# A change to a kernel

A Trainium2 kernel in Tile. Each change is traced through the code before it is run; then its result is given, and at the end why.

## The inputs

From the reference program:

~~~python
D_MODEL = 1024
BATCH = 1
SEQ = 512
DEPTH = 2
MEM_LEN = 256
GRID_W = 64
CHUNK = 128
Q_BLOCK = 128
EPS = 1e-6
GM_GROUPS = 4
GM_GROUP_DIM = 128
GM_WIDTH = GM_GROUPS * GM_GROUP_DIM
HEAD_DIM = 64
N_Q_HEADS = 8
N_KV_HEADS = 2
Q_PER_KV = N_Q_HEADS // N_KV_HEADS
ATT_WIDTH = N_Q_HEADS * HEAD_DIM
KV_WIDTH = N_KV_HEADS * HEAD_DIM
ROPE_THETA = 10000.0
MIX_WIDTH = GM_WIDTH + ATT_WIDTH
IN_WIDTH = 2 * GM_WIDTH + ATT_WIDTH + 2 * KV_WIDTH
SPLITS = (GM_WIDTH, 2 * GM_WIDTH, 2 * GM_WIDTH + ATT_WIDTH, 2 * GM_WIDTH + ATT_WIDTH + KV_WIDTH)
X_HEADS = 4
X_HEAD_DIM = D_MODEL // X_HEADS
N_EXPERTS = 16
EC_FACTOR = 2
EXPERT_FF = 1024
kernel_name = 'hybrid_gmlp_gqa_ec_encoder'
_drawn_inputs = setup_inputs
def setup_inputs(seed: int = 0) -> dict:
    key = jax.random.key(seed)
    ks = jax.random.split(key, 24)
    def nrm(k, shape, scale):
        return jax.random.normal(k, shape, jnp.float32) * scale
    def gain(k, shape):
        return 1.0 + 0.05 * jax.random.normal(k, shape, jnp.float32)
    L, D = DEPTH, D_MODEL
    return {
        'x': nrm(ks[0], (BATCH, SEQ, D), 1.0),
        'mem': nrm(ks[1], (BATCH, MEM_LEN, D), 1.0),
        'mix_norm_g': gain(ks[2], (L, D)),
        'w_in': nrm(ks[3], (L, D, IN_WIDTH), D ** -0.5),
        'gm_v_norm_g': gain(ks[4], (L, GM_WIDTH)),
        'gm_w_s': nrm(ks[5], (L, GM_GROUPS, CHUNK, CHUNK), CHUNK ** -0.5),
        'gm_b_s': gain(ks[6], (L, GM_GROUPS, CHUNK)),
        'q_norm_g': gain(ks[7], (L, HEAD_DIM)),
        'k_norm_g': gain(ks[8], (L, HEAD_DIM)),
        'branch_norm_g': gain(ks[9], (L, 2, GM_WIDTH)),
        'w_out': nrm(ks[10], (L, MIX_WIDTH, D), MIX_WIDTH ** -0.5),
        'xattn_norm_g': gain(ks[11], (L, D)),
        'mem_norm_g': gain(ks[12], (D,)),
        'xattn_w_q': nrm(ks[13], (L, D, D), D ** -0.5),
        'xattn_w_kv': nrm(ks[14], (L, D, 2 * D), D ** -0.5),
        'xattn_w_o': nrm(ks[15], (L, D, D), D ** -0.5),
        'ffn_norm_g': gain(ks[16], (L, D)),
        'w_router': nrm(ks[17], (L, D, N_EXPERTS), D ** -0.5),
        'w_gate': nrm(ks[18], (L, N_EXPERTS, D, EXPERT_FF), D ** -0.5),
        'w_up': nrm(ks[19], (L, N_EXPERTS, D, EXPERT_FF), D ** -0.5),
        'w_down': nrm(ks[20], (L, N_EXPERTS, EXPERT_FF, D), EXPERT_FF ** -0.5),
        'final_norm_g': gain(ks[21], (D,)),
    }
def setup_inputs(seed=0):
    import zlib
    import numpy as np
    out = dict(_drawn_inputs(seed))
    spreads = {}
    factors = {'xattn_norm_g': 5.971, 'mem_norm_g': 5.861, 'ffn_norm_g': 2.703}
    for name, (base, spread) in spreads.items():
        noise = np.random.default_rng([zlib.crc32(name.encode()), seed]).standard_normal(out[name].shape)
        drawn = base * np.exp(spread * noise) if base else spread * noise
        out[name] = jnp.asarray(drawn.astype(out[name].dtype))
    for name, factor in factors.items():
        out[name] = (out[name] * factor).astype(out[name].dtype)
    return out
~~~

## The kernel

This version passes the check below. Parts that the changes do not touch are left out, as marked.

~~~python
import functools
import itertools
import math
from contextlib import ExitStack
import numpy as np
import concourse.bass as bass
import concourse.mybir as mybir
F32 = mybir.dt.float32
F32R = mybir.dt.float32r
I32 = mybir.dt.int32
BF16 = mybir.dt.bfloat16
AF = mybir.ActivationFunctionType
ALU = mybir.AluOpType
AX = mybir.AxisListType
PSUM = bass.MemoryType.PSUM
P = 128
D = 1024
S = 512
L = 2
M = 256
TT = S // P
KD = D // P
NE = 16
CAP = 64
FF = 1024
NH = 8
EPS = 1e-6
class Pieces:
    def __init__(self, t):
        self.t, self.i = t, 0
    def tile(self, shape, dt, name, tag):
        i, n = self.i, shape[1]
        self.i = (i + n) % self.t.shape[1]
        return self.t[:, i:i + n]
def build(tc, a, out):
# ... lines 36 to 38 left out
    def pool(stack, name, bufs=1, **kw):
        return stack.enter_context(tc.tile_pool(name=name, bufs=bufs, reuse_waits="tile", **kw))
    base = pool(es, "base")
    wk = pool(es, "wk", 2)
    RD, RM = 4, 15
    kvp = pool(es, "kvp", 2, side="right")
    KV_FROM = 3
    ring, spare, loads = [None], [False], [0]
    ps = ent(tc.tile_pool(name="ps", bufs=4, space=PSUM))
    def bank(tag):
        return ps.tile([P, 512], F32, name=tag, tag=tag, bufs=4 if tag == "acc" else 2)
    turn = [0]
    def bank2():
        turn[0] ^= 1
        return bank("ms"[turn[0]])
    def slot(shape, dt, nm):
        loads[0] += 1
        if spare[0] and loads[0] % 8 == 0:
            return kvp.tile(shape, dt, name=nm, tag="k")
        return ring[0].tile(shape, dt, name=nm, tag="w")
    def load(src, b, c):
        t = slot([P, b, c], F32, "w")
        nc.sync.dma_start(t, src)
        return t
    def split_ps(p, hi, lo, col=None):
        if col is None:
            first = nc.scalar.activation(hi, p, AF.Copy)
            nc.vector.tensor_tensor(lo, p, hi.bitcast(F32), op=ALU.subtract)
        else:
            first = nc.scalar.activation(hi, p, AF.Copy, scale=col)
            nc.vector.scalar_tensor_tensor(lo, p, col, hi.bitcast(F32), op0=ALU.mult, op1=ALU.subtract)
        return first
    def mm3(o, lh, ll, rh, rl, start, stop):
        nc.tensor.matmul(o, lh, rh, start=start, stop=False)
        nc.tensor.matmul(o, lh, rl, start=False, stop=False)
        nc.tensor.matmul(o, ll, rh, start=False, stop=stop)
    def sumsq(dst, src, n):
        j = wk.tile([P, 512], BF16, name="junk", bufs=1)
        return nc.scalar.activation(j[:, 0:n], src, AF.Square, accum_out=dst)
    def rstd_from(dst, ssq, n, more=None):
        sh = list(ssq.shape)
        w = max(math.prod(sh[1:]), TT)
        if len(sh) == 2:
            v, t = (wk.tile([P, w], F32, name=nm, tag=f"{nm}{w}")[:, 0:sh[1]] for nm in ("nv", "nt"))
        else:
            v, t = (wk.tile(sh, F32, name=nm, tag=f"{nm}{w}") for nm in ("nv", "nt"))
# ... lines 85 to 101 left out
    def warm(n, after):
        p = bank("acc")
        for _ in range(n):
            nosync(nc.tensor.matmul(p[:, 0:P], ident, ident, start=True, stop=True), after, "fills a wait")
    def x_stats():
        return (wk.tile([P, 2, TT], F32, name="ssq_x", tag="ssq_x"), wk.tile([P, TT], F32, name="r_x", tag="r_x"))
    def half_sumsq(ssq, t, half, src=None):
        return sumsq(ssq[:, half, t:t + 1], (x if src is None else src)[:, t, half * 512:(half + 1) * 512], 512)
    def tsl(t):
        return slice(t * P, (t + 1) * P)
    def nosync(after, before, why):
        tc.add_manual_dep(after.ins, before.ins.name,
                          mybir.DependencyInfo(mybir.DependencyClass.NoSync, mybir.DependencyReason.DATA), reason=why)
    WARM = (12, (2, 1, 1, 1, 1, 1, 1, 1), 4, 3)
    x = base.tile([P, TT, D], F32, name="x")
    xin = a["x"].rearrange("(t p) d -> p t d", p=P)
    nc.sync.dma_start(x[:, 0], xin[:, 0])
    ident = base.tile([P, P], F32, name="ident")
    nc.scalar.dma_start(ident, a["cst"][:, 0:P])
    cols = base.tile([P, 80], F32, name="cols")
    nc.scalar.dma_start(cols, a["cols"])
    rkc = base.tile([P, P + 1], F32, name="rkc")
    earlier, slots = rkc[:, 0:P], rkc[:, P:]
    wrt = base.tile([P, KD, L * NE], F32, name="wrt")
    sel = base.tile([P, L, NE], F32, name="sel")
    ones = base.tile([P, 1], F32, name="ones")
    nc.vector.memset(ones, 1.0)
    ones_b = base.tile([P, 64], BF16, name="ones_b")
    nc.vector.memset(ones_b, 1.0)
    C_MIX, C_XAT, C_FFN, C_BR, C_MEM, C_BS = 0, 16, 32, 48, 64, 72
    def col(base_, l, k):
        return cols[:, base_ + l * 8 + k:base_ + l * 8 + k + 1]
    def x_transposed(hs, t, halves=(0, 1), tag=None):
        for half in halves:
            p = bank(tag) if tag else bank2()
            for kk in range(4):
                k = half * 4 + kk
                nc.tensor.transpose(p[:, tsl(kk)], x[:, t, tsl(k)], ident)
            p3 = p.rearrange("p (k s) -> p k s", k=4)
            last = split_ps(p3, hs[half][0][:, :, tsl(t)], hs[half][1][:, :, tsl(t)])
        return last
    def aT_tiles(aTp):
        return [(aTp.tile([P, 4, S], F32R, name="ah", tag="aT"), aTp.tile([P, 4, S], F32R, name="al", tag="aT"))
                for _ in range(2)]
    def stream(wp, src, c0, width, gain=None):
        kp = 2048 // width
        n = 512 // width
        v = src.rearrange("(k p) c -> p k c", p=P)
        nk = v.shape[1]
        for k0 in range(0, nk, kp):
            wt = load(v[:, k0:k0 + kp, c0:c0 + width], kp, width)
            yield from split_w(wp, wt, k0, gain)
    def split_sb(src, hi, lo, eng):
        nc.scalar.activation(hi, src, AF.Copy)
        eng.tensor_tensor(lo, src, hi.bitcast(F32), op=ALU.subtract)
    def split_w(wp, wt, k0, gain=None, eng=None):
        kp, width = wt.shape[1], wt.shape[2]
        n = 512 // width
        for s0 in range(0, kp, n):
            hi = wp.tile([P, n, width], F32R, name="wh", tag="wh")
            lo = wp.tile([P, n, width], F32R, name="wl", tag="wl")
# ... lines 163 to 168 left out
            yield [(k0 + s0 + i, hi[:, i], lo[:, i]) for i in range(n)]
    def tok_group(wp, tag, aT, src, c0, width, evac, gain=None, post=None, mids=(), by=None, parts=None):
        mids = list(mids)
        banks = [bank(tag) if tag else bank2() for _ in range(TT)]
        nk = src.shape[0] // P
        def mm(part, t):
            for k, wh, wl in part:
                h, lo = aT[k // 4]
                mm3(banks[t][:, 0:width], h[:, k % 4, tsl(t)], lo[:, k % 4, tsl(t)], wh, wl, k == 0, k == nk - 1)
        held = []
        for part in parts or stream(wp, src, c0, width, gain):
            if post is not None and part[-1][0] >= nk - 2 * len(part):
                held += part
                if part[-1][0] < nk - 1:
                    continue
                part = held
                for t in range(TT + 1):
                    if t < TT:
                        mm(part, t)
                        evac(t, banks[t][:, 0:width])
                    if t > 0:
                        post(t - 1)
                return
            for one in part:
                for t in range(TT):
                    mm([one], t)
            if mids:
                for _ in range(-(-len(mids) // ((by or nk - 2) - part[-1][0]))):
                    mids.pop(0)()
        for t in range(TT):
            evac(t, banks[t][:, 0:width])
    mem_src = a["mem"].rearrange("(t p) d -> p t d", p=P)
    def kv_tiles():
        spare[0] = False
        return kvp.tile([P, KD, M], F32, name="KT", tag="k"), kvp.tile([P, 2, D], F32, name="V", tag="k")
    rm = base.tile([P, 2], F32, name="rm")
    def mem_transposed(mem, mTh, mTl, first):
        if first:
            ssm = wk.tile([P, 2, 2], F32, name="ssm")
# ... lines 208 to 221 left out
    def kv_stream(wp, l, q):
        return stream(wp, a["xattn_w_kv"][l], q * 512, 512)
    def k_group(wp, n, mTs, KT, parts):
        ac = [bank("acc") for _ in range(4)]
        for part in parts:
            for k, wh, wl in part:
                for c in range(4):
                    mm3(ac[c][:, 0:M], wh[:, tsl(c)], wl[:, tsl(c)], mTs[0][:, k], mTs[1][:, k], k == 0, k == KD - 1)
        for c in range(4):
            nc.scalar.copy(KT[:, n * 4 + c], ac[c][:, 0:M])
    def v_group(wp, n, mTs, V, parts):
        ac = [bank("acc") for _ in range(2)]
        for part in parts:
            for k, wh, wl in part:
                for c in range(2):
                    mm3(ac[c], mTs[0][:, k, tsl(c)], mTs[1][:, k, tsl(c)], wh, wl, k == 0, k == KD - 1)
        for c in range(2):
            nc.scalar.copy(V[:, c, n * 512:(n + 1) * 512], ac[c])
    class Final:
        def __init__(self):
            (a01, self.r), (b01, _) = x_stats(), x_stats()
            self.ssq = [a01[:, 0], a01[:, 1], b01[:, 0], b01[:, 1]]
            o = [slot([P, 2, D], F32, "o") for _ in range(2)]
            self.o = [o[t // 2][:, t % 2] for t in range(TT)]
        def load_gain(self):
            self.fg = slot([P, D], F32, "fg")
            nc.sync.dma_start(self.fg, a["fg"])
        def added(self, c0, cw, t):
            i = (0, 512, 768).index(c0)
            sumsq(self.ssq[i][:, t:t + 1], x[:, t, c0:c0 + cw], cw)
            if i == 2 and t in (0, TT - 1):
                self.scale(0 if t == 0 else 1, t + 1)
        def scale(self, t0, t1):
            if t0 == 0:
                for t in range(2):
# ... lines 257 to 268 left out
    for l in range(L):
# ... lines 270 to 277 left out
        at = pool(s1, f"at{l}")
        hT = aT_tiles(aTp)
        ssq, rx = x_stats()
# ... lines 281 to 293 left out
        rows = at.tile([P, 768], F32, name="rows")
        nc.sync.dma_start(rows, a["rows"][:, l])
        wsT = at.tile([P, 4, P], F32, name="wsT")
        nc.sync.dma_start(wsT, a["wsT"][:, l * 4:(l + 1) * 4])
        rp = at.tile([P, 2, 2, TT, 64], F32, name="rp")
# ... lines 299 to 307 left out
        qd = at.tile([P, TT, 8, 64], F32, name="qd", tag="qd")
        kd = at.tile([P, TT, 2, 64], F32, name="kd")
        vv = at.tile([P, TT, P], F32, name="vv")
        sq = wk.tile([P, TT, 10], F32, name="sq")
        def qk_in(src, dst, nh, i, t, ssq):
            r = rx[:, t:t + 1]
            s3 = src.rearrange("p (h d) -> p h d", h=nh)
            raw = at.tile([P, 8, 64], F32, name="raw", tag="rj", bufs=3)[:, 0:nh]
            nc.scalar.activation(raw, s3, AF.Copy, scale=r)
            j = at.tile([P, 8, 64], F32, name="rj", tag="rj", bufs=3)[:, 0:nh]
# ... lines 318 to 321 left out
            t1 = at.tile([P, 8, 64], F32, name="rt", tag="rj", bufs=3)[:, 0:nh]
# ... lines 323 to 329 left out
        def kv_evac(t, b):
            qk_in(b[:, 0:P], kd[:, t], 2, 1, t, sq[:, t, 8:10])
            nc.scalar.activation(vv[:, t], b[:, P:M], AF.Copy, scale=rx[:, t:t + 1])
        banks = [bank2() for _ in range(TT)]
        parts = [[], []]
        def kv_mm(half, t):
            if t == 0:
                for part in split_w(wp, kv_w[half], half * 4, gmix):
                    parts[half] += part
            for k, wh, wl in parts[half]:
                h, lo = hT[half]
                mm3(banks[t][:, 0:256], h[:, k % 4, tsl(t)], lo[:, k % 4, tsl(t)], wh, wl, k == 0, k == KD - 1)
# ... lines 342 to 347 left out
        for half, t in seq:
# ... lines 349 to 352 left out
        def pair_transposed(src, h):
            p = bank("m")
            for t in range(TT):
                nc.tensor.transpose(p[:, tsl(t)], src[:, t, h:h + 2].rearrange("p h d -> p (h d)"), ident)
            return p
        HALF = (slice(0, 64), slice(64, P))
        ks = []
        def k_scaled():
            rk = wk.tile([P, TT, 2], F32, name="rk")
            rstd_from(rk, sq[:, :, 8:10], 64)
            nc.vector.tensor_tensor(kd, kd, rk[:, :, :, None].broadcast_to([P, TT, 2, 64]), op=ALU.mult)
        kp = []
        def k_stack(i):
            if i == 0:
                kp.append(pair_transposed(kd, 0))
            p, own, other = kp[0], HALF[i], HALF[1 - i]
            kh = at.tile([P, S], F32R, name="kh", bufs=2)
            kl = at.tile([P, S], F32R, name="kl", bufs=2)
            split_ps(p[own], kh[own], kl[own])
            nc.scalar.activation(kh[other], p[own], AF.Copy)
            nc.vector.tensor_tensor(kl[other], p[own], kh[own].bitcast(F32), op=ALU.subtract)
            ks.append((kh, kl))
        def rest():
            pass
# ... lines 377 to 379 left out
        qsc = wk.tile([P, TT, 8], F32, name="qsc")
        rstd_from(qsc, sq[:, :, 0:8], 64)
        nqsc = wk.tile([P, TT, 8], F32, name="nqsc")
        nc.vector.tensor_scalar(nqsc, qsc, -0.125, None, op0=ALU.mult)
        nc.vector.tensor_scalar(qsc, qsc, 0.125, None, op0=ALU.mult)
        ath = atp.tile([P, 4, S], F32R, name="ath", tag="a2")
        atl = atp.tile([P, 4, S], F32R, name="atl", tag="a2")
        sqs = at.tile([P, S], F32, name="sqs")
        last_exp = [None]
        def q_stack(h):
            p = pair_transposed(qd, h)
            both = []
            for i in range(2):
                own, other = HALF[i], HALF[1 - i]
                qs = at.tile([P, S], F32R, name="qs", bufs=3)
                nc.scalar.activation(qs[own], p[own], AF.Copy)
                nc.vector.tensor_tensor(qs[other], p[own], qs[own].bitcast(F32), op=ALU.subtract)
                both.append(qs)
            return both
        def probs(h, qs, t):
# ... lines 400 to 403 left out
            m = wk.tile([P, 1], F32, name="m", bufs=4)
            nc.vector.tensor_reduce(m, s, axis=AX.X, op=ALU.max)
            nb = wk.tile([P, 1], F32, name="nb", bufs=4)
            nc.vector.tensor_tensor(nb, m, nqsc[:, t, h:h + 1], op=ALU.mult)
            pt = at.tile([P, S], F32, name="P", bufs=7)
            rs = wk.tile([P, 1], F32, name="rs", bufs=4)
            last_exp[0] = nc.scalar.activation(pt, s, AF.Exp, bias=nb, scale=qsc[:, t, h:h + 1], accum_out=rs)
            ri = wk.tile([P, 1], F32, name="ri", bufs=4)
# ... lines 412 to 414 left out
        def p_transposed(Ps, kt):
            p = bank("m")
            for t in range(TT):
                nc.tensor.transpose(p[:, tsl(t)], Ps[t][:, tsl(kt)], ident)
            o = at.tile([P, S], F32, name="PT", bufs=5)
            nc.scalar.copy(o, p)
            return o
        def pv_step(pv, hp, kt, pair):
            kvh = hp // 2
            for i in range(2):
                nc.tensor.matmul(pv[i * 64:(i + 1) * 64], vv[:, kt, kvh * 64:(kvh + 1) * 64], pair[i],
                                 start=kt == 0, stop=kt == TT - 1)
        def pv_out(pv, hp):
            if hp == 0:
                nc.scalar.activation(sqs, pv, AF.Square)
            else:
                sqt = at.tile([P, S], F32, name="sqt", tag="rj", bufs=3)
                nc.scalar.activation(sqt, pv, AF.Square)
                nc.gpsimd.tensor_tensor(sqs, sqs, sqt, op=ALU.add)
            split_ps(pv, ath[:, hp], atl[:, hp], col(C_BR, l, 4 + hp))
# ... lines 435 to 453 left out
        v = at.tile([P, TT, S], F32, name="v")
        u = at.tile([P, TT, S], F32, name="u", tag="qd")
        ssv = wk.tile([P, TT], F32, name="ssv")
        tok_group(wp, "acc", hT, w_in, 512, 512,
                  lambda t, b: nc.vector.tensor_scalar(v[:, t], b, rx[:, t:t + 1], None, op0=ALU.mult), gmix)
        def gelu(dst, src, **kw):
            g = nc.scalar.activation(dst, src, AF.Gelu_apprx_tanh, **kw)
            nosync(g, last_exp, "one table switch")
# ... lines 462 to 465 left out
        rv = wk.tile([P, TT], F32, name="rv")
# ... lines 467 to 470 left out
        r_at = wk.tile([P, TT], F32, name="r_at")
# ... lines 472 to 474 left out
        rstd_from(r_at, pss[:, 0:TT], 512)
        def out_proj(tag, pair, r0, n, r, **kw):
            def evac(t, b):
                xs_ = x[:, t, n * 512:(n + 1) * 512]
                nc.vector.scalar_tensor_tensor(xs_, b, r[:, t:t + 1], xs_, op0=ALU.mult, op1=ALU.add)
            tok_group(wp, tag, [pair], a["w_out"][l][r0:r0 + 512], n * 512, 512, evac, **kw)
        ssg = wk.tile([P, TT], F32, name="ssg")
        r_gm = wk.tile([P, TT], F32, name="r_gm")
        gmh = aTp.tile([P, 4, S], F32R, name="gmh", tag="aT")
        gml = aTp.tile([P, 4, S], F32R, name="gml", tag="aT")
# ... lines 485 to 496 left out
        for t in range(TT):
            sumsq(ssg[:, t:t + 1], u[:, t], 512)
        rstd_from(r_gm, ssg, 512)
        s1.close()
        out_proj("acc", (ath, atl), 512, 0, r_at)
        out_proj("acc", (ath, atl), 512, 1, r_at)
        if l == 0:
            mTs = [atp.tile([P, KD, M], F32R, name="mT", tag="a2") for _ in range(2)]
            mem_transposed(load(mem_src, 2, D), *mTs, first=True)
            KT, V = kv_tiles()
        out_proj("acc", (gmh, gml), 0, 0, r_gm)
        s3 = ExitStack()
        xb = pool(s3, f"xb{l}")
        hT = [(aTp.tile([P, 4, S], F32R, name="ah", tag="aT"), aTp.tile([P, 4, S], F32R, name="al", tag="aT")),
              (xb.tile([P, 4, S], F32R, name="ah1", tag="ah1"), xb.tile([P, 4, S], F32R, name="al1", tag="al1"))]
        ssq, rx = x_stats()
        def x1_done(half):
            def f(t):
                x_transposed(hT, t, (half,))
                half_sumsq(ssq, t, half)
            return f
        out_proj("acc", (gmh, gml), 0, 1, r_gm, post=x1_done(1),
                 mids=[functools.partial(x1_done(0), t) for t in range(TT)])
        rstd_from(rx, ssq[:, 0], D, ssq[:, 1])
        xsc = wk.tile([P, TT], F32, name="xsc")
        nc.vector.tensor_scalar(xsc, rx, 1.0 / 16.0, None, op0=ALU.mult)
        nxsc = wk.tile([P, TT], F32, name="nxsc")
# ... lines 524 to 527 left out
        qh = xb.tile([P, KD, S], F32R, name="qh")
        ql = xb.tile([P, KD, S], F32R, name="ql")
        def q_group(n):
            ac = [bank("acc") for _ in range(4)]
            for part in stream(wp, a["xattn_w_q"][l], n * 512, 512, (C_XAT, l)):
                for k, wh, wl in part:
                    h, lo = hT[k // 4]
                    for c in range(4):
                        mm3(ac[c], wh[:, tsl(c)], wl[:, tsl(c)], h[:, k % 4], lo[:, k % 4], k == 0, k == KD - 1)
            for c in range(4):
                split_ps(ac[c], qh[:, n * 4 + c], ql[:, n * 4 + c])
        def scores(hp):
            Ps, kk = [], []
            for i in range(2):
                h = 2 * hp + i
                hi = xb.tile([P, 2, M], F32R, name="kh", bufs=2)
                lo = xb.tile([P, 2, M], F32R, name="kl", bufs=2)
                split_ps(KT[:, 2 * h:2 * h + 2], hi, lo)
                kk.append((hi, lo))
            for t in range(TT):
                s = bank("s")
                for i in range(2):
                    h = 2 * hp + i
                    for c in range(2):
                        mm3(s[:, i * M:(i + 1) * M], qh[:, 2 * h + c, tsl(t)], ql[:, 2 * h + c, tsl(t)],
                            kk[i][0][:, c], kk[i][1][:, c], c == 0, c == 1)
                m = wk.tile([P, 2], F32, name="m2", bufs=4)
                nc.vector.tensor_reduce(m, s.rearrange("p (i m) -> p i m", i=2), axis=AX.X, op=ALU.max)
                nb = wk.tile([P, 2], F32, name="nb2", bufs=4)
                nc.vector.tensor_scalar(nb, m, nxsc[:, t:t + 1], None, op0=ALU.mult)
                pt = xb.tile([P, 2, M], F32, name="P", bufs=8)
                rs = wk.tile([P, 2], F32, name="rs2", bufs=4)
# ... lines 560 to 562 left out
                ri = wk.tile([P, 2], F32, name="ri2", bufs=4)
                nc.vector.reciprocal(ri, rs)
                for i in range(2):
                    nc.vector.tensor_scalar(pt[:, i], pt[:, i], ri[:, i:i + 1], None, op0=ALU.mult)
                Ps.append(pt)
            return Ps
        q_group(0)
# ... lines 570 to 576 left out
        for hp, Ps in ((0, P0), (1, P1)):
            oh = aTp.tile([P, 4, S], F32R, name="oh", tag="aT")
            ol = aTp.tile([P, 4, S], F32R, name="ol", tag="aT")
            for i in range(2):
                h = 2 * hp + i
                Vh = xb.tile([P, 2, M], F32R, name="Vh", tag="kh", bufs=2)
                Vl = xb.tile([P, 2, M], F32R, name="Vl", tag="kl", bufs=2)
                split_ps(V[:, :, h * M:(h + 1) * M], Vh, Vl)
                PT = []
                pp = xb.tile([P, 4, S], F32R, name="PT4", tag=("ah1", "al1")[i])
                for mt in range(2):
                    p = bank("m")
                    for t in range(TT):
                        nc.tensor.transpose(p[:, tsl(t)], Ps[t][:, i, tsl(mt)], ident)
                    ph, pl = pp[:, 2 * mt], pp[:, 2 * mt + 1]
                    split_ps(p, ph, pl)
                    PT.append((ph, pl))
                for c in range(2):
                    o = bank("acc")
                    for mt in range(2):
                        mm3(o, Vh[:, mt, tsl(c)], Vl[:, mt, tsl(c)], PT[mt][0], PT[mt][1], mt == 0, mt == 1)
                    split_ps(o, oh[:, 2 * i + c], ol[:, 2 * i + c])
            oT.append((oh, ol))
        s3.close()
        s2.close()
        rst = ExitStack()
        ring[0] = pool(rst, f"ringm{l}", RM, side="right")
        spare[0] = True
        def o_evac(n):
            def f(t, b):
                xs_ = x[:, t, n * 512:(n + 1) * 512]
                nc.vector.tensor_tensor(xs_, b, xs_, op=ALU.add)
            return f
        tok_group(wp, "acc", oT, a["xattn_w_o"][l], 0, 512, o_evac(0))
        ssq, rx = x_stats()
        plg, pl = bank("s"), bank("s")
        pl = pl[:, 0:2 * TT * NE].rearrange("p (h t e) -> p h t e", h=2, t=TT)
        lgA = wk.tile([P, TT, NE], F32, name="lgA", bufs=1)
        xt2 = pool(dense, f"x2t{l}", 2)
        x2t = {}
        def x2_transposed(t, half):
            p = bank("m")
            for kk in range(4):
                nc.tensor.transpose(p[:, tsl(kk)], x[:, t, tsl(half * 4 + kk)], ident)
            half_sumsq(ssq, t, half)
            x2t[t, half] = xt2.tile([P, 4, P], F32, name="x2t")
            nc.scalar.copy(x2t[t, half], p.rearrange("p (k s) -> p k s", k=4))
        def x2_logits(t, half):
            for kk in range(4):
                nc.tensor.matmul(plg[kk * 32:(kk + 1) * 32, tsl(t)], wrt[:, half * 4 + kk], x2t[t, half][:, kk],
                                 start=True, stop=True)
            part = xt2.tile([P, P], F32, name="lgp", bufs=1)
            nc.scalar.copy(part, plg[:, tsl(t)])
            pe[0] = nc.tensor.matmul(pl[:, half, t], part, sel[:, l], start=True, stop=True)
            if half == 0 and t == TT - 1:
                nc.scalar.copy(lgA, pl[:, 0])
        def x2_done(t):
            x2_transposed(t, 1)
            if t > 0:
                x2_logits(t - 1, 1)
        mids = [(0, 0), (0, 1), (1, 0), (0, 2), (1, 1), (0, 3), (1, 2), (1, 3)]
        tok_group(wp, "acc", oT, a["xattn_w_o"][l], 512, 512, o_evac(1), post=x2_done,
                  mids=[functools.partial((x2_transposed, x2_logits)[f], t, 0) for f, t in mids])
        x2_logits(TT - 1, 1)
        dense.close()
        wps.close()
        mo = ExitStack()
        ext = pool(mo, f"ext{l}", 2)
        mp = pool(mo, f"mo{l}")
        lg = mp.tile([P, TT, NE], F32, name="lg", tag="hs0")
        sm = wk.tile([P, TT], F32, name="sm")
        aff = mp.tile([P, TT, NE // 2, 3], F32, name="aff")
        def bc(v):
            return v[:, :, None].broadcast_to([P, TT, NE])
        rstd_from(rx, ssq[:, 0], D, ssq[:, 1])
        nc.vector.tensor_tensor(lg, pl[:, 1], lgA, op=ALU.add)
        nc.vector.tensor_reduce(sm, lg, axis=AX.X, op=ALU.max)
        nc.vector.tensor_tensor(lg, lg, bc(sm), op=ALU.subtract)
        nc.vector.tensor_tensor(lg, lg, bc(rx), op=ALU.mult)
        nc.scalar.activation(lg, lg, AF.Exp)
        nc.vector.tensor_reduce(sm, lg, axis=AX.X, op=ALU.add)
        nc.vector.reciprocal(sm, sm)
        nc.vector.tensor_tensor(aff[:, :, :, 1:3], lg.rearrange("p t (r e) -> p t r e", e=2),
                                sm[:, :, None, None].broadcast_to([P, TT, NE // 2, 2]), op=ALU.mult)
        nc.gpsimd.tensor_copy(aff[:, :, :, 0:1], rx[:, :, None, None].broadcast_to([P, TT, NE // 2, 1]))
        last_row = [None]
        cnt, oSs = {}, {}
        def rank_rows(pr):
            ab = [mp.tile([P, S], F32, name="ab", tag=f"hs{e}") for e in range(2)]
            for e in range(2):
                p = bank2()
                for t in range(TT):
                    pe[0] = nc.tensor.transpose(p[:, tsl(t)], aff[:, t, pr, 1 + e:2 + e].broadcast_to([P, P]), ident)
                last_row[0] = nc.scalar.copy(ab[e], p)
                if e == 0:
                    first = p
            return ab + [first]
        def rank_compare(pr, e, ab):
            res = []
            for j in range(TT):
                src = ab[2] if pr == 0 and e == 0 and j == 0 else ab[e]
                c = mp.tile([P, S + P], BF16, name="cmp", bufs=4)
                own = aff[:, j, pr, 1 + e:2 + e]
                w = (j + 1) * P
                nc.vector.tensor_scalar(c[:, 0:w], src[:, 0:w], own, None, op0=ALU.is_lt)
                if w < S:
                    nc.vector.tensor_scalar(c[:, w:S], src[:, w:S], own, None, op0=ALU.is_le)
                if pr == 0 and e == 0 and j < 3:
                    if j == 0:
                        tie = mp.tile([P, 3, P], BF16, name="tie", tag="xkl", bufs=2)
                        for i in range(3):
                            nc.gpsimd.tensor_scalar(tie[:, i], ab[e][:, tsl(i)], aff[:, i, pr, 1 + e:2 + e], None,
                                                    op0=ALU.is_equal)
                        nc.gpsimd.tensor_tensor(tie, tie, earlier[:, None, :].broadcast_to([P, 3, P]), op=ALU.mult)
                    res.append((c[:, 0:S], tie[:, j]))
                else:
                    nc.vector.scalar_tensor_tensor(c[:, S:], ab[e][:, tsl(j)], own, earlier,
                                                   op0=ALU.is_equal, op1=ALU.mult)
                    res.append((c[:, 0:S], c[:, S:]))
            return res
        def rank_count(pr, e, cs, fill=()):
            if e == 0:
                cnt[pr] = bank2()
            o = cnt[pr][e * 64:(e + 1) * 64]
            for j, (c, _) in enumerate(cs):
                if fill:
                    warm(fill[e * 4 + j], pe[0])
                pe[0] = nc.tensor.matmul(o, ones_b, c, start=j == 0, stop=False)
            for j, (_, c) in enumerate(cs):
                pe[0] = nc.tensor.matmul(o[:, tsl(j)], ones_b, c, start=False, stop=j == TT - 1)
            if e == 1:
                oSs[pr] = mp.tile([P, S], F32R, name="oS", bufs=2)
                p = cnt.pop(pr)
                for h in range(2 if pr == 0 else 1):
                    hs_ = slice(h * M, S if pr else (h + 1) * M)
                    nc.vector.tensor_scalar(oSs[pr][:, hs_], p[:, hs_], slots, None, op0=ALU.is_equal)
        wg_, wu_, wd_ = a["w_gate"][l], a["w_up"][l], a["w_down"][l]
        def wload(src, e, k0, c0, cw=512, kw=4):
            if not xs and c0 > 0 and k0 == 4 and e % 2 and src is not wd_:
                t = ext.tile([P, 4, 512], F32, name="w", tag="x")
                nc.sync.dma_start(t, src[e].rearrange("(k p) c -> p k c", p=P)[:, k0:k0 + 4, c0:c0 + cw])
                return t
            return load(src[e].rearrange("(k p) c -> p k c", p=P)[:, k0:k0 + kw, c0:c0 + cw], kw, cw)
        rsl = mp.tile([P, 8], F32, name="rsl")
        gx = mp.tile([P, 8], F32, name="gx")
        def slot_scalars(pr, oG):
            p = bank2()
            for t in range(TT):
                nc.tensor.matmul(p[:, 0:3], oG[:, t].bitcast(F32), aff[:, t, pr], start=t == 0, stop=t == TT - 1)
            nc.vector.tensor_copy(rsl[:, pr:pr + 1], p[:, 0:1])
            for e in range(2):
                sl = slice(e * 64, (e + 1) * 64)
                nc.vector.tensor_copy(gx[sl, pr:pr + 1], p[sl, 1 + e:2 + e])
        def gather(pr, src):
            oG = mp.tile([P, TT, P], F32R, name="oG")
            p = bank2()
            for t in range(TT):
                pe[0] = nc.tensor.transpose(p[:, tsl(t)], oSs[pr][:, tsl(t)].bitcast(F32), ident)
            for h in range(2 if pr == 0 else 1):
                h2 = slice(h * 2, TT if pr else (h + 1) * 2)
                nc.scalar.copy(oG[:, h2], p.rearrange("p (t s) -> p t s", t=TT)[:, h2])
            if pr == 0:
                warm(WARM[3], pe[0])
            xT = mp.tile([P, KD, P], F32, name="xT")
            def step(c):
                f = slice(c * M, (c + 1) * M)
                p = bank2()
                for t0 in (0, 2):
                    xkh = mp.tile([P, 2, M], F32R, name="xkh", bufs=2)
                    xkl = mp.tile([P, 2, M], F32R, name="xkl", bufs=2)
                    nc.scalar.activation(xkh, src[t0 // 2][:, :, f], AF.Copy)
                    eng = nc.vector if pr == 0 and c == 1 else nc.gpsimd
                    eng.tensor_tensor(xkl, src[t0 // 2][:, :, f], xkh.bitcast(F32), op=ALU.subtract)
                    for t in range(2):
                        nc.tensor.matmul(p[:, 0:M], oG[:, t0 + t], xkh[:, t], start=t0 + t == 0, stop=False)
                        nc.tensor.matmul(p[:, 0:M], oG[:, t0 + t], xkl[:, t], start=False, stop=t0 + t == TT - 1)
                xg = mp.tile([P, M], F32, name="xg")
                nc.scalar.copy(xg, p[:, 0:M])
                return xg
            def turned(c, xg):
                p = bank2()
                for i in range(2):
                    nc.tensor.transpose(p[:, tsl(i)], xg[:, tsl(i)], ident)
                g2 = cols[:, C_FFN + l * 8 + 2 * c:C_FFN + l * 8 + 2 * c + 2]
                nc.vector.tensor_tensor(xT[:, 2 * c:2 * c + 2], p[:, 0:M].rearrange("p (i s) -> p i s", i=2),
                                        g2[:, :, None].broadcast_to([P, 2, P]), op=ALU.mult)
            return oG, xT, lambda c: turned(c, step(c))
        warm(WARM[0], pe[0])
        ab = rank_rows(0)
        for e in range(2):
            cs = rank_compare(0, e, ab)
            rank_count(0, e, cs, WARM[1])
        warm(WARM[2], pe[0])
        oG, xT, step = gather(0, (x[:, 0:2], x[:, 2:4]))
        xs = []
        for pr in range(NE // 2):
# ... lines 773 to 777 left out
            def later(i, f, *args):
                todo[i].append(functools.partial(f, *args))
            if q < NE // 2:
                later(0, lambda: rr.extend(rank_rows(q)))
                for e in range(2):
                    later(e, lambda e: cc.update({e: rank_compare(q, e, rr)}), e)
                    later(e + 1, lambda e: rank_count(q, e, cc[e]), e)
                later(3, lambda: gg.extend(gather(q, xs)))
                for c in range(4):
                    later(4 + c, lambda c: gg[2](c), c)
                later(7, lambda: slot_scalars(q, gg[0]))
            def between(i):
                for f in todo[i]:
                    f()
            hTs = [None, None]
            def hidden(n, ga, ua):
                hs = mp.tile([P, 512], F32, name="hs", tag=f"hs{n}")
                nc.scalar.activation(hs, ga, AF.Silu, scale=rs1)
                nc.vector.scalar_tensor_tensor(hs, ua, rs1, hs, op0=ALU.mult, op1=ALU.mult)
                return hs
            def hidden_transposed(n, hs):
                p = bank2()
                for j in range(4):
                    nc.tensor.transpose(p[:, tsl(j)], hs[:, tsl(j)], ident)
                hTs[n] = mp.tile([P, 4, P], F32, name=f"hT{n}")
                nc.vector.tensor_copy(hTs[n], p.rearrange("p (j s) -> p j s", j=4))
            def scatter(c0, cw, y):
                yh = mp.tile([P, 512], F32R, name="yh", tag="xkh", bufs=2)[:, 0:cw]
                yl = mp.tile([P, 512], F32R, name="yl", tag="xkl", bufs=2)[:, 0:cw]
                split_ps(y, yh, yl, gx[:, pr:pr + 1])
                def add():
                    for t in range(TT):
                        o = bank2()[:, 0:cw]
                        nc.tensor.matmul(o, oSs[pr][:, tsl(t)], yh, start=True, stop=False)
                        nc.tensor.matmul(o, oSs[pr][:, tsl(t)], yl, start=False, stop=True)
                        xs_ = x[:, t, c0:c0 + cw]
                        nc.vector.tensor_tensor(xs_, o, xs_, op=ALU.add)
                        if final is not None:
                            final.added(c0, cw, t)
                return add
            hss = []
            for n in range(2):
                acc = [bank("acc") for _ in range(2)]
                for k0 in (0, 4):
                    ws = {(gi, e): wload(src, ee[e], k0, n * 512) for e in range(2) for gi, src in enumerate((wg_, wu_))}
                    if pr == 0 and n == 0:
                        step(k0 // 2)
                    for gi in range(2):
                        for k in range(k0, k0 + 4):
                            if pr == 0 and n == 0 and gi == 0 and k == k0 + 1:
                                step(k0 // 2 + 1)
                            for e in range(2):
                                nc.tensor.matmul(acc[gi][e * 64:(e + 1) * 64], xT[:, k, e * 64:(e + 1) * 64],
                                                 ws[gi, e][:, k - k0], start=k == 0, stop=k == KD - 1)
                    if n == 1 and k0 == 0:
                        hidden_transposed(0, hss[0])
                    between(2 * n + k0 // 4)
                    if pr == 0 and n == 0 and k0 == 4:
                        slot_scalars(0, oG)
                    if pr == 0 and n == 1 and k0 == 4:
                        for i in range(2):
                            xs.append(ext.tile([P, 2, D], F32, name="xs", tag="x"))
                            nc.scalar.copy(xs[i], x[:, 2 * i:2 * i + 2])
                hss.append(hidden(n, *acc))
            parts = ((0, 512), (512, 512)) if q < NE // 2 else ((0, 512), (512, 256), (768, 256))
            final = Final() if q == NE // 2 and l + 1 == L else None
            for n, (c0, cw) in enumerate(parts):
                y = bank("acc")[:, 0:cw]
                for k0, kw in ((0, 4), (4, 4)) if n < 2 else ((0, 4), (4, 2), (6, 2)):
                    wd = [wload(wd_, ee[e], k0, c0, cw, kw) for e in range(2)]
                    for k in range(k0, k0 + kw):
                        for e in range(2):
                            nc.tensor.matmul(y[e * 64:(e + 1) * 64], hTs[k // 4][:, k % 4, e * 64:(e + 1) * 64],
                                             wd[e][:, k - k0], start=k == 0, stop=k == KD - 1)
                    if n == 0 and k0 == 0:
                        hidden_transposed(1, hss[1])
                    if n < 2:
                        between(4 + 2 * n + k0 // 4)
                    if n > 0 and k0 == 0:
                        add()
                if final is not None and n + 1 == len(parts):
                    final.load_gain()
                add = scatter(c0, cw, y)
            add()
            between(8)
            if gg:
                oG, xT, step = gg
            if l + 1 < L and KV_FROM <= pr < KV_FROM + 4:
                n = pr - KV_FROM
                if n == 0:
                    mTs = [slot([P, KD, M], F32R, "mT") for _ in range(2)]
                    kvw = Pieces(slot([P, 4, 512], F32R, "wkv"))
                    KT, V = kv_tiles()
                    mem_transposed(load(mem_src, 2, D), *mTs, first=False)
                (k_group if n < 2 else v_group)(kvw, n % 2, mTs, KT if n < 2 else V, kv_stream(kvw, l + 1, n))
            oSs.pop(pr)
        mo.close()
        rst.close()
    es.close()
_BIG = ("w_in", "w_out", "xattn_w_q", "xattn_w_kv", "xattn_w_o", "w_gate", "w_up", "w_down")
def host_arrays(inp):
# ... lines 879 to 883 left out
    def cols(v):
        return v.reshape(-1, P).T
# ... lines 886 to 892 left out
    row = np.stack([np.concatenate([g["gm_v_norm_g"][l]] + qk[4 * l:4 * l + 4]) for l in range(L)])
    arr["rows"] = np.ascontiguousarray(np.broadcast_to(row, (P,) + row.shape))
    arr["fg"] = np.ascontiguousarray(np.broadcast_to(g["final_norm_g"], (P, D)))
    arr["wsT"] = np.ascontiguousarray(g["gm_w_s"].transpose(3, 0, 1, 2).reshape(P, L * 4, P))
    arr["wrt"] = np.ascontiguousarray(g["w_router"].reshape(L, KD, P, NE).transpose(2, 1, 0, 3).reshape(P, KD, L * NE))
    arr["sel"] = np.ascontiguousarray(np.tile(np.eye(32, dtype=f), (4, 1)).reshape(P, L, NE))
    t = np.arange(S)
# ... lines 900 to 909 left out
def kernel(**inputs):
# ... lines 911 to 913 left out
    arr = host_arrays(inputs)
    nc = bacc.Bacc("TRN2", target_bir_lowering=False, num_devices=1)
    a = {k: nc.dram_tensor("i_" + k, v.shape, mybir.dt.from_np(v.dtype), kind="ExternalInput").ap()
         for k, v in arr.items()}
    out = nc.dram_tensor("o_x", (S, D), F32, kind="ExternalOutput").ap()
# ... lines 919 to 923 left out
~~~

## The check

Each version is built for the chip and then run in the instruction-level simulator with its race detector on. The run must end, and the outputs must be finite and agree with the reference within bounds. A version can fail by a data race, a semaphore race, a deadlock, NaN or inf, wrong values, a read of memory that it has not written, or a refusal by the build. The simulator fills memory that was never written with NaN and refuses most reads of bytes that still belong to an earlier tile. Tile gives a tile its slot at its first write; tiles of one tag take their slots in the order in which the code first writes them, while other ready work may be reordered; a deadlock over slots is found when the kernel is built.

## Change 1, to the kernel above

~~~diff
--- before.py
+++ after.py
@@ -604,8 +604,10 @@
         spare[0] = True
         def o_evac(n):
             def f(t, b):
-                xs_ = x[:, t, n * 512:(n + 1) * 512]
-                nc.vector.tensor_tensor(xs_, b, xs_, op=ALU.add)
+                w = 256 if n and t == TT - 1 else 512
+                for c in range(0, 512, w):
+                    xs_ = x[:, t, n * 512 + c:n * 512 + c + w]
+                    nc.vector.tensor_tensor(xs_, b[:, c:c + w], xs_, op=ALU.add)
             return f
         tok_group(wp, "acc", oT, a["xattn_w_o"][l], 0, 512, o_evac(0))
         ssq, rx = x_stats()
@@ -615,29 +617,51 @@
         xt2 = pool(dense, f"x2t{l}", 2)
         x2t = {}
         def x2_transposed(t, half):
-            p = bank("m")
-            for kk in range(4):
-                nc.tensor.transpose(p[:, tsl(kk)], x[:, t, tsl(half * 4 + kk)], ident)
-            half_sumsq(ssq, t, half)
             x2t[t, half] = xt2.tile([P, 4, P], F32, name="x2t")
-            nc.scalar.copy(x2t[t, half], p.rearrange("p (k s) -> p k s", k=4))
+            nq = 2 if half and t == TT - 1 else 1
+            w = 4 // nq
+            for q in range(nq):
+                p = bank("m" if nq == 1 else "acc")
+                for kk in range(w):
+                    nc.tensor.transpose(p[:, tsl(kk)], x[:, t, tsl(half * 4 + q * w + kk)], ident)
+                c0 = half * 512 + q * w * P
+                if nq == 2 and q == 0:
+                    part = wk.tile([P, 1], F32, name="m", bufs=4)
+                    sumsq(part, x[:, t, c0:c0 + w * P], w * P)
+                    nc.vector.tensor_tensor(ssq[:, 0, t:t + 1], ssq[:, 0, t:t + 1], part, op=ALU.add)
+                else:
+                    sumsq(ssq[:, half, t:t + 1], x[:, t, c0:c0 + w * P], w * P)
+                (nc.vector.tensor_copy if q else nc.scalar.copy)(
+                    x2t[t, half][:, q * w:(q + 1) * w], p[:, 0:w * P].rearrange("p (k s) -> p k s", k=w))
+        lgp = {}
         def x2_logits(t, half):
             for kk in range(4):
-                nc.tensor.matmul(plg[kk * 32:(kk + 1) * 32, tsl(t)], wrt[:, half * 4 + kk], x2t[t, half][:, kk],
-                                 start=True, stop=True)
-            part = xt2.tile([P, P], F32, name="lgp", bufs=1)
-            nc.scalar.copy(part, plg[:, tsl(t)])
-            pe[0] = nc.tensor.matmul(pl[:, half, t], part, sel[:, l], start=True, stop=True)
-            if half == 0 and t == TT - 1:
-                nc.scalar.copy(lgA, pl[:, 0])
+                pe[0] = nc.tensor.matmul(plg[kk * 32:(kk + 1) * 32, tsl(t)], wrt[:, half * 4 + kk], x2t[t, half][:, kk],
+                                         start=True, stop=True)
+            if half == 1:
+                lgp[t] = xt2.tile([P, P], F32, name="lgp", bufs=1)
+                nc.scalar.copy(lgp[t], plg[:, tsl(t)])
+            elif t == TT - 1:
+                lgp[0] = xt2.tile([P, 4, P], F32, name="lg0", tag="x2t")
+                nc.scalar.copy(lgp[0], plg.rearrange("p (t s) -> p t s", t=TT))
+        def x2_summed(t, half):
+            pe[0] = nc.tensor.matmul(pl[:, half, t], lgp[t] if half else lgp[0][:, t], sel[:, l], start=True, stop=True)
+        def half0_summed():
+            for t in range(TT):
+                x2_summed(t, 0)
+            nc.scalar.copy(lgA, pl[:, 0])
         def x2_done(t):
             x2_transposed(t, 1)
+            if t > 1:
+                x2_summed(t - 2, 1)
             if t > 0:
                 x2_logits(t - 1, 1)
         mids = [(0, 0), (0, 1), (1, 0), (0, 2), (1, 1), (0, 3), (1, 2), (1, 3)]
         tok_group(wp, "acc", oT, a["xattn_w_o"][l], 512, 512, o_evac(1), post=x2_done,
-                  mids=[functools.partial((x2_transposed, x2_logits)[f], t, 0) for f, t in mids])
+                  mids=[functools.partial((x2_transposed, x2_logits)[f], t, 0) for f, t in mids] + [half0_summed])
+        x2_summed(TT - 2, 1)
         x2_logits(TT - 1, 1)
+        x2_summed(TT - 1, 1)
         dense.close()
         wps.close()
         mo = ExitStack()
@@ -659,28 +683,28 @@
         nc.vector.tensor_tensor(aff[:, :, :, 1:3], lg.rearrange("p t (r e) -> p t r e", e=2),
                                 sm[:, :, None, None].broadcast_to([P, TT, NE // 2, 2]), op=ALU.mult)
         nc.gpsimd.tensor_copy(aff[:, :, :, 0:1], rx[:, :, None, None].broadcast_to([P, TT, NE // 2, 1]))
-        last_row = [None]
         cnt, oSs = {}, {}
         def rank_rows(pr):
             ab = [mp.tile([P, S], F32, name="ab", tag=f"hs{e}") for e in range(2)]
+            n = 2 if pr == 0 else 1
             for e in range(2):
-                p = bank2()
-                for t in range(TT):
-                    pe[0] = nc.tensor.transpose(p[:, tsl(t)], aff[:, t, pr, 1 + e:2 + e].broadcast_to([P, P]), ident)
-                last_row[0] = nc.scalar.copy(ab[e], p)
-                if e == 0:
-                    first = p
-            return ab + [first]
+                for h in range(n):
+                    p, w = bank2(), TT // n
+                    for t in range(h * w, (h + 1) * w):
+                        pe[0] = nc.tensor.transpose(p[:, tsl(t - h * w)],
+                                                    aff[:, t, pr, 1 + e:2 + e].broadcast_to([P, P]), ident)
+                    (nc.vector.tensor_copy if h and e == 0 else nc.scalar.copy)(
+                        ab[e][:, h * w * P:(h + 1) * w * P], p[:, 0:w * P])
+            return ab
         def rank_compare(pr, e, ab):
             res = []
             for j in range(TT):
-                src = ab[2] if pr == 0 and e == 0 and j == 0 else ab[e]
                 c = mp.tile([P, S + P], BF16, name="cmp", bufs=4)
                 own = aff[:, j, pr, 1 + e:2 + e]
                 w = (j + 1) * P
-                nc.vector.tensor_scalar(c[:, 0:w], src[:, 0:w], own, None, op0=ALU.is_lt)
+                nc.vector.tensor_scalar(c[:, 0:w], ab[e][:, 0:w], own, None, op0=ALU.is_lt)
                 if w < S:
-                    nc.vector.tensor_scalar(c[:, w:S], src[:, w:S], own, None, op0=ALU.is_le)
+                    nc.vector.tensor_scalar(c[:, w:S], ab[e][:, w:S], own, None, op0=ALU.is_le)
                 if pr == 0 and e == 0 and j < 3:
                     if j == 0:
                         tie = mp.tile([P, 3, P], BF16, name="tie", tag="xkl", bufs=2)
@@ -728,29 +752,41 @@
                 sl = slice(e * 64, (e + 1) * 64)
                 nc.vector.tensor_copy(gx[sl, pr:pr + 1], p[sl, 1 + e:2 + e])
         def gather(pr, src):
+            split = {}
+            def split_tokens(c):
+                f = slice(c * M, (c + 1) * M)
+                split[c] = []
+                early = pr == 0 and c == 1
+                for i in range(2):
+                    kw = [dict(tag=f"hT{i}"), dict(tag=f"hs{i}")] if early else [dict(bufs=2)] * 2
+                    xkh = mp.tile([P, 2, M], F32R, name="xkh", **kw[0])
+                    xkl = mp.tile([P, 2, M], F32R, name="xkl", **kw[1])
+                    nc.scalar.activation(xkh, src[i][:, :, f], AF.Copy)
+                    eng = nc.vector if early else nc.gpsimd
+                    eng.tensor_tensor(xkl, src[i][:, :, f], xkh.bitcast(F32), op=ALU.subtract)
+                    split[c].append((xkh, xkl))
+            if pr == 0:
+                split_tokens(0)
+                split_tokens(1)
             oG = mp.tile([P, TT, P], F32R, name="oG")
-            p = bank2()
-            for t in range(TT):
-                pe[0] = nc.tensor.transpose(p[:, tsl(t)], oSs[pr][:, tsl(t)].bitcast(F32), ident)
-            for h in range(2 if pr == 0 else 1):
-                h2 = slice(h * 2, TT if pr else (h + 1) * 2)
-                nc.scalar.copy(oG[:, h2], p.rearrange("p (t s) -> p t s", t=TT)[:, h2])
+            n = 2 if pr == 0 else 1
+            for h in range(n):
+                p, w = bank2(), TT // n
+                for t in range(w):
+                    pe[0] = nc.tensor.transpose(p[:, tsl(t)], oSs[pr][:, tsl(h * w + t)].bitcast(F32), ident)
+                nc.scalar.copy(oG[:, h * w:(h + 1) * w], p[:, 0:w * P].rearrange("p (t s) -> p t s", t=w))
             if pr == 0:
                 warm(WARM[3], pe[0])
             xT = mp.tile([P, KD, P], F32, name="xT")
-            def step(c):
-                f = slice(c * M, (c + 1) * M)
+            def gathered(c):
+                if c not in split:
+                    split_tokens(c)
                 p = bank2()
-                for t0 in (0, 2):
-                    xkh = mp.tile([P, 2, M], F32R, name="xkh", bufs=2)
-                    xkl = mp.tile([P, 2, M], F32R, name="xkl", bufs=2)
-                    nc.scalar.activation(xkh, src[t0 // 2][:, :, f], AF.Copy)
-                    eng = nc.vector if pr == 0 and c == 1 else nc.gpsimd
-                    eng.tensor_tensor(xkl, src[t0 // 2][:, :, f], xkh.bitcast(F32), op=ALU.subtract)
-                    for t in range(2):
-                        nc.tensor.matmul(p[:, 0:M], oG[:, t0 + t], xkh[:, t], start=t0 + t == 0, stop=False)
-                        nc.tensor.matmul(p[:, 0:M], oG[:, t0 + t], xkl[:, t], start=False, stop=t0 + t == TT - 1)
-                xg = mp.tile([P, M], F32, name="xg")
+                for t in range(TT):
+                    xkh, xkl = split[c][t // 2]
+                    nc.tensor.matmul(p[:, 0:M], oG[:, t], xkh[:, t % 2], start=t == 0, stop=False)
+                    nc.tensor.matmul(p[:, 0:M], oG[:, t], xkl[:, t % 2], start=False, stop=t == TT - 1)
+                xg = mp.tile([P, M], F32, name="xg", **(dict(tag="cmp", bufs=4) if pr == 0 and c == 1 else {}))
                 nc.scalar.copy(xg, p[:, 0:M])
                 return xg
             def turned(c, xg):
@@ -760,7 +796,11 @@
                 g2 = cols[:, C_FFN + l * 8 + 2 * c:C_FFN + l * 8 + 2 * c + 2]
                 nc.vector.tensor_tensor(xT[:, 2 * c:2 * c + 2], p[:, 0:M].rearrange("p (i s) -> p i s", i=2),
                                         g2[:, :, None].broadcast_to([P, 2, P]), op=ALU.mult)
-            return oG, xT, lambda c: turned(c, step(c))
+            def step(c, more=None):
+                xgs = [gathered(i) for i in (c, more) if i is not None]
+                for i, xg in zip((c, more), xgs):
+                    turned(i, xg)
+            return oG, xT, step
         warm(WARM[0], pe[0])
         ab = rank_rows(0)
         for e in range(2):
@@ -821,11 +861,11 @@
                 for k0 in (0, 4):
                     ws = {(gi, e): wload(src, ee[e], k0, n * 512) for e in range(2) for gi, src in enumerate((wg_, wu_))}
                     if pr == 0 and n == 0:
-                        step(k0 // 2)
+                        step(0, 1) if k0 == 0 else step(2)
                     for gi in range(2):
                         for k in range(k0, k0 + 4):
-                            if pr == 0 and n == 0 and gi == 0 and k == k0 + 1:
-                                step(k0 // 2 + 1)
+                            if pr == 0 and n == 0 and gi == 0 and k == 5:
+                                step(3)
                             for e in range(2):
                                 nc.tensor.matmul(acc[gi][e * 64:(e + 1) * 64], xT[:, k, e * 64:(e + 1) * 64],
                                                  ws[gi, e][:, k - k0], start=k == 0, stop=k == KD - 1)
~~~

### Trace

1. Hunks in order.
   - `o_evac`: for n=1, t=3, two adds of 256 columns on an "acc" bank and `x`.
   - `x2_transposed`: the (3, 1) call uses two "acc" banks, a `wk` "m" column, and DVE for the second copy.
   - `x2_logits`, `x2_summed`, `half0_summed`: half 0 of `plg` is copied once to `lg0` (tag "x2t"); the `sel` matmuls move later; mids grow from 8 to 9.
   - `rank_rows`: pair 0 uses two banks per expert, and the PSUM source `first` and `last_row` go.
   - `gather`: token splits are hoisted for pair 0, borrowing tags "hT0/1", "hs0/1" and "cmp"; `oG` goes through two banks; `step(c, more)`.
   - Main loop: `step(0, 1)`, `step(2)`, then `step(3)` at k=5.

2. `o_evac`. With n=1, t=3, `range(0, 512, 256)` gives c=0 and 256, covering x columns 512:768 and 768:1024. Otherwise w=512 and one trip runs. In both, `b[:, c:c + w]` matches x in width, and only one input is in PSUM. Coverage is exact.

3. Do all nine mids run before the posts? `xattn_w_o` has nk=8, and at width 512 each part holds one k. Posts begin with held k=6, 7. Pops: ceil(9/6)=2, ceil(7/5)=2, ceil(5/4)=2, ceil(3/3)=1, 1, 1. After k=5 none is left. `half0_summed` is ninth, after the half-0 logits of t=3, so `lg0` exists.

4. Slots of "x2t" (two). First writes in order: (0,0) A, (1,0) B, (2,0) A after logits 0, (3,0) B after logits 1, `lg0` A after logits 2, (0,1) B after logits 3, (1,1) A after `half0_summed`. The last of these releases comes from a mid, before any post. Then (2,1) needs logits (0,1), called in post 1, and (3,1) needs logits (1,1), called in post 2. Each release precedes its waiter in code. `lg0` is 4*128*4 = 2048 bytes, the size of `x2t`.

5. Single-slot `lgp`. Post 1: logits 0. Post 2: summed 0, then logits 1. Post 3: summed 1, then logits 2. Afterwards: summed 2, logits 3, summed 3. Each reader comes before the next writer. The key `lgp[0]` holds `lg0` during `half0_summed` and is rebound only in post 1, so `lgp[0][:, t]` and the later `lgp[0]` have the right shapes. `dense.close()` follows summed 3.

6. Is `plg` damaged by carrying four column blocks before the copy? Each matmul writes 32 partitions with `start=True`. The Trainium skill's PSUM page says such a start clears the bits of its bank and quadrant but not the data, and nothing here accumulates afterwards. Blocks t=0..2 therefore survive until the copy. Half 1 overwrites only after that read, a dependency Tile records. In `pl`, half 0 occupies columns 0:64 and half 1 columns 64:128, each (half, t) block finished in one matmul.

7. `x2_transposed(3, 1)`: q=0 takes k=4, 5 and columns 512:768; q=1 takes k=6, 7 and 768:1024. They fill x2t blocks 0:2 and 2:4, all that logits reads. The first quarter's sum goes into `part`, then is added to `ssq[:, 0, 3]`, already written by mid (3, 0). The second lands in `ssq[:, 1, 3]`. `rstd_from(rx, ssq[:, 0], D, ssq[:, 1])` receives both; its body is partly left out, but the two arguments carry the full square sum. Its "acc" banks follow the four of `tok_group`. `evac(0)` and `evac(1)` free slots before this post, so no wait closes on itself.

8. `rank_rows(0)`: w=2, h=0 writes `ab[e][:, 0:256]`, h=1 writes 256:512, with bank columns `t - 2h` in 0, 1. For later pairs w=4. All comparisons now read `ab[e]`, fully written. No printed line reads `last_row`; part of the pair loop's head is left out. GpSimd's tie test still reads `ab` in SBUF, which is legal.

9. PSUM rotation. Pair 0 adds two `bank2` calls in `rank_rows` and one in `gather`, flipping parity. Could a held `cnt` bank block? In the first pair loop, `rank_count(1, 0)` holds one from `between(1)`; `slot_scalars(0, oG)` and `hidden_transposed(0, ...)` come before `rank_count(1, 1)`. Those take the other tag and the second buffer of the same tag. Either parity has room.

10. Early splits. For c=0, "xkl" has `tie` in one slot. The first xkl takes the other, and the second waits for `tie`, whose PE reader `rank_count(0, 0)` precedes `gather`. For c=1, xkl takes hs0 and hs1 after `ab[0]` and `ab[1]`, both last read in the earlier `rank_compare` calls. Is there a cycle with the next owners? `rank_rows(1)` takes hs0/hs1 in `between(0)`, after `step(0, 1)` has traced the reading matmuls. hT0/hT1 next go to `hidden_transposed`, later still. All these tiles are 2 KiB, so no borrowed slot grows.

11. `gathered(c)`: t=0, 1 use split pair 0 and t=2, 3 pair 1, with index `t % 2`; start at t=0 and stop at t=3 as before. For pair 0, `src` is x, and splits 2 and 3 occur in n=0, before the first `scatter`. For later pairs `gather(q, xs)` does not split at once, because `split_tokens` is called early only under `pr == 0`. The calls `gg[2](c)` start in `between(4)`, after `xs` is filled at n=1, k0=4. An empty-list index is thereby excluded.

12. `oG`: source blocks `h * 2 + t` fill all four. `step(0, 1)` makes two gathered tiles before turning either. One xg uses its own slot; the other takes "cmp", 1024 bytes in a 1280-byte slot, whose old owner is read by `rank_count(0, 1)`. New pair-1 comparisons come in `between(0)`, after `turned`. `step(0, 1)` makes xT 0:4, `step(2)` 4:6 before k=4, and `step(3)` 6:8 before k=6. With one argument, zip stops at one entry.

13. The added operands are legal: DVE and ACT read PSUM, and GpSimd sees SBUF only. The summation order for t=3 changes by rounding alone.

14. No fault was found. The riskiest new access is the early xkl in "hs0/hs1" between two generations of `ab`; `step(0, 1) if k0 == 0 else step(2)` closes it by placing its readers before `between(0)`. The forecast is a pass, with residual risk in the unprinted lines.

Verdict before the run: it passes the check (chance of passing: 88 in 100).

### Result

The version passed the check.

## Why change 1 passed

A near version deadlocked:

~~~text
DeadlockException: Deadlock detected!
Tile xs_4171 (needed by I-4172, InstTensorCopy from kernel.py::880) is waiting for a slot of tag 'x' of pool 'ext0' (bufs=2); all of that tag's slots are held by w_4143, w_4145.
Tile xg_4016 (needed by I-4017, InstTensorCopy from kernel.py::790) is waiting for a slot of tag 'cmp' of pool 'mo0' (bufs=4); all of that tag's slots are held by cmp_3976, cmp_3980, cmp_3984, cmp_3988.
Tile m_4061 (needed by I-4062, InstMatmult from kernel.py::728) is waiting for a slot of tag 'm' (without tag= or offset=, a tile's tag is its name) of pool 'ps' (bufs=2); all of that tag's slots are held by m_4007, m_4032.
[cut]
~~~

From that version to this one:

~~~diff
--- before.py
+++ after.py
@@ -787,5 +787,5 @@
                     nc.tensor.matmul(p[:, 0:M], oG[:, t], xkh[:, t % 2], start=t == 0, stop=False)
                     nc.tensor.matmul(p[:, 0:M], oG[:, t], xkl[:, t % 2], start=False, stop=t == TT - 1)
-                xg = mp.tile([P, M], F32, name="xg", tag="cmp", bufs=4)
+                xg = mp.tile([P, M], F32, name="xg", **(dict(tag="cmp", bufs=4) if pr == 0 and c == 1 else {}))
                 nc.scalar.copy(xg, p[:, 0:M])
                 return xg
~~~

The fragile place is the slot of `xg`. The passing line lends "cmp" only under `if pr == 0 and c == 1`. That tile is written in `step(0, 1)`, before `between(0)`; the four "cmp" slots then belong to `rank_compare(0, 1)`, whose readers in `rank_count(0, 1)` are already issued. The other pair-0 pieces use the tag "xg".

In the near version every `xg` used "cmp". `step(2)` runs after `between(0)`, where `rank_compare(1, 0)` makes four comparison tiles. Their readers, the matmuls of `rank_count(1, 0)`, stand in `between(1)`, after `step(2)` and `step(3)`. The message shows this: `xg_4016` waits while `cmp_3976`, `cmp_3980`, `cmp_3984` and `cmp_3988` hold all four slots. `m_4061`, likely the count bank, waits on `m_4007` and `m_4032`; `m_4007` is likely the gathered bank that only the blocked copy into `xg_4016` frees. The `xs_4171` line is likely a consequence.

The rule comes from the check and the message: tiles of one tag get slots in code order, and a slot returns only after its old tile's readers. By the printed code, pieces of later pairs start in `between(4)`, after both counts, so the loan would be free there (not run alone).

On a chip. No chip run of this version is shown, and a pass in the simulator leaves that open.

The trace in hindsight. The forecast was right. Step 12 decided it: it gives the borrowed "cmp" slot's old readers as `rank_count(0, 1)` and places the pair-1 comparisons in `between(0)`, after `turned`. Its count of 1024 bytes in a 1280-byte slot recomputes. The trace stopped short of `step(2)` and `step(3)`, which run while pair-1 comparisons fill all four slots and are safe only because c=2 and c=3 keep the tag "xg"; step 14 ranked "hs0/hs1" as riskier instead. Steps 7 and 8 lean on partly left-out code, `rstd_from` and the pair loop's head, and say so. The pass settles the doubts over bank parity in step 9 and slot rotation in steps 4 and 10.

To carry over. When a tile borrows another tag's slots, list every call that makes the tile and check, for each, that a slot is free or that a current holder's last readers need nothing from the borrower, directly or through other slots. A loan safe for c=1 of `gathered` was not safe for c=2, one `between` later.
